# A change to a kernel

A Trainium2 kernel in Tile for eight cores. Each change is traced through the code before it is run; then its result is given, and at the end why.

## The inputs

From the reference program:

~~~python
D_MODEL = 2048
BATCH = 1
SEQ = 256
DEPTH = 1
CHUNK = 64
EPS = 1e-6
SSM_EXPAND = 2
D_INNER = SSM_EXPAND * D_MODEL
SSM_HEAD_DIM = 64
SSM_HEADS = D_INNER // SSM_HEAD_DIM
SSM_GROUPS = 8
SSM_HPG = SSM_HEADS // SSM_GROUPS
SSM_STATE = 128
SSM_CONV = 4
CONV_DIM = D_INNER + 2 * SSM_GROUPS * SSM_STATE
ATTN_HEAD_DIM = 128
ATTN_Q_HEADS = 16
ATTN_KV_HEADS = 4
ATTN_QPK = ATTN_Q_HEADS // ATTN_KV_HEADS
ATTN_SCALE = ATTN_HEAD_DIM ** -0.5
IDX_HEADS = 16
IDX_HEAD_DIM = 64
IDX_SCALE = (IDX_HEAD_DIM ** -0.5) * (IDX_HEADS ** -0.5)
TOPK_MAX = 256
Q_BLOCK = 128
N_BRANCHES = 2
D_FF = 2 * D_MODEL
FFN_CONV = 3
IN_SPLITS = (D_INNER, CONV_DIM, SSM_HEADS,
             ATTN_Q_HEADS * ATTN_HEAD_DIM, ATTN_KV_HEADS * ATTN_HEAD_DIM, ATTN_KV_HEADS * ATTN_HEAD_DIM,
             IDX_HEADS * IDX_HEAD_DIM, IDX_HEAD_DIM, IDX_HEADS,
             N_BRANCHES * D_MODEL)
D_IN_PROJ = sum(IN_SPLITS)
kernel_name = "hybrid_ssd_dsa_gated_sandwich"
~~~

The reference program's inputs, by name, type and shape, before any split over the cores:

~~~text
x: bfloat16 [1, 256, 2048]
norm_mix_pre: bfloat16 [1, 2048]
norm_mix_post: bfloat16 [1, 2048]
norm_ffn_pre: bfloat16 [1, 2048]
norm_ffn_post: bfloat16 [1, 2048]
w_in: bfloat16 [1, 2048, 18576]
b_gate: bfloat16 [1, 4096]
conv_xbc_w: bfloat16 [1, 4, 6144]
conv_xbc_b: bfloat16 [1, 6144]
dt_bias: bfloat16 [1, 64]
a_log: bfloat16 [1, 64]
d_skip: bfloat16 [1, 64]
ssm_norm: bfloat16 [1, 4096]
w_ssm_out: bfloat16 [1, 4096, 2048]
w_attn_out: bfloat16 [1, 2048, 2048]
w_mix_out: bfloat16 [1, 2048, 2048]
w_up: bfloat16 [1, 2048, 8192]
conv_ffn_w: bfloat16 [1, 3, 8192]
conv_ffn_b: bfloat16 [1, 8192]
w_down: bfloat16 [1, 4096, 2048]
~~~

## The kernel

This version passes the check below. Parts that the changes do not touch are left out, as marked.

~~~python
from concourse import mybir
import concourse.bass as bass
BF = mybir.dt.bfloat16
F32 = mybir.dt.float32
ALU = mybir.AluOpType
AF = mybir.ActivationFunctionType
AX = mybir.AxisListType
G = [list(range(8))]
EPS = 1e-6
NEG = -1e30
GONE = -3e38
SCALE = 128 ** -0.5
O_Z, O_X, O_B, O_C, O_DT = 0, 4096, 8192, 9216, 10240
O_Q, O_K, O_V = 10304, 12352, 12864
O_QI, O_KI, O_WI, O_G = 13376, 14400, 14464, 14480
def input_shard_spec():
    return {}
def exchange(tc, out, in_, pattern, kind, sizes=None, stream=None):
    kw = {kind: pattern}
    if sizes:
        kw["sizes"] = sizes
    with tc.collective(replica_groups=G, shared_outs=[out], sems=1, stream=stream) as cc:
        (recv,) = cc.sems
        inc = cc.remote_dma_broadcast_einops(out, in_, remote_sem=recv, **kw)
        cc.wait_inc(recv, inc, acquire=[out])
def kernel(tc, ins, outs):
    nc = tc.nc
    out = outs[0]
    V, S, P, T = nc.vector, nc.scalar, nc.gpsimd, nc.tensor
# ... lines 30 to 35 left out
    ):
        def ps(shape=(128, 2, 256), dt=F32, name="ps"):
            return pp.tile(list(shape), dt, name=name, tag="ps")
        def wt(name):
            return wp.tile([128, 16, 256], BF, name=name, tag="w")
        def tmp(name):
            return wk.tile([128, 256], F32, name=name, tag="f1", bufs=6)
        def b8(name, shape=(128, 16, 256)):
            return big.tile(list(shape), BF, name=name, tag="b8", bufs=5)
        last = []
        def dma(out, in_):
            return nc.sync.dma_start(out=out, in_=in_)
        def after(d, ins):
            tc.add_manual_dep(d.ins, ins.ins.name, mybir.DependencyInfo(mybir.DependencyClass.Sync, mybir.DependencyReason.DATA),
                              reason="an exchange goes first")
        def load(out, in_, ahead=2):
            d = dma(out=out, in_=in_)
            if len(last) >= ahead + 3:
                tc.add_manual_dep(d.ins, last[-ahead].ins.name, mybir.DependencyInfo(mybir.DependencyClass.Sync, mybir.DependencyReason.DATA),
                                  reason="bounded load queue")
            last.append(d)
        pid = nc.sync.partition_id()
        w_in = ins["w_in"][0]
        rows_pre = cst.tile([16, 128], BF, name="rows_pre")
        dma(out=rows_pre[:], in_=ins["norm_mix_pre"][0].rearrange("(k p) -> k p", p=128))
        x_sb = b8("x_sb", (128, 2, 2048))
        for tt in range(2):
            for hf in range(2):
                dma(out=x_sb[:, tt, hf * 1024:(hf + 1) * 1024],
                    in_=ins["x"][0, tt * 128:(tt + 1) * 128, hf * 1024:(hf + 1) * 1024])
        def wcols(dst, lo, n, lo2=None):
            load(out=dst, in_=w_in[:, bass.ds(lo, n)].rearrange("(k p) c -> p k c", p=128))
        def wrows(name, src, k0):
            t = wt(name)
            load(out=t[:], in_=src[k0 * 128:(k0 + 16) * 128, bass.ds(pid * 256, 256)].rearrange("(k p) c -> p k c", p=128))
            return t
        cxw = cst.tile([8, 6, 128], BF, name="cxw")
        cfw = cst.tile([8, 8, 128], BF, name="cfw")
        bgr = cst.tile([2, 256], BF, name="bgr")
        prow = cst.tile([24, 128], BF, name="prow")
        dtb = cst.tile([128, 1], BF, name="dtb")
        alog = cst.tile([128, 1], BF, name="alog")
        dsk = cst.tile([128, 4], BF, name="dsk")
        adm = cst.tile([32, 256], F32, name="adm")
        admt = nc.inline_tensor(_admissible(), name="adm_table")
        x_own = cst.tile([128, 2, 256], BF, name="x_own")
# ... lines 82 to 86 left out
        def flat(ap):
            return ap.rearrange("p a b -> p (a b)")
        def rows(lo, n, src):
            return lambda: dma(out=prow[lo:lo + n, :], in_=src.rearrange("(t p) -> t p", p=128))
# ... lines 91 to 115 left out
        def few(n):
            for _ in range(min(n, len(small))):
                small.pop(0)()
# ... lines 119 to 157 left out
        xfin = cst.tile([128, 2, 256], BF, name="xfin")
        gfin = cst.tile([128, 256], BF, name="gfin")
        dma(out=xfin[:], in_=ins["x"][0].rearrange("(T q) (b f) -> (q b) T f", T=2, b=8)[bass.ds(pid * 128, 128)])
        dma(out=gfin[:], in_=ins["norm_ffn_post"][0].rearrange("(b f) -> b f", b=8).unsqueeze(0).to_broadcast([16, 8, 256]))
        wu, wd = [], []
        def load_up(j, hf, behind=None):
            t = wt(f"wu{j}{hf}")
            load(out=t[:], in_=ins["w_up"][0, :, bass.ds(pid * 512 + 4096 * hf + 256 * j, 256)].rearrange("(k p) c -> p k c", p=128))
            if behind is not None:
                after(last[-1], behind)
            wu.append(t)
        def load_down(j, behind=None):
            t = wp.tile([128, 2, 2048], BF, name=f"wd{j}", tag="w")
            load(out=t[:], in_=ins["w_down"][0, bass.ds(pid * 512 + 256 * j, 256), :].rearrange("(k p) c -> p k c", p=128))
            if behind is not None:
                after(last[-1], behind)
            wd.append(t)
        load_up(0, 0)
        idb = cst.tile([128, 128], BF, name="idb")
        P.memset(idb[:], 1.0)
        P.affine_select(out=idb[:], in_=idb[:], pattern=[[-1, 128]], compare_op=ALU.is_equal, fill=0.0, base=0, channel_multiplier=1)
        mhalf = cst.tile([128, 2], F32, name="mhalf")
        P.memset(mhalf[:], -0.5)
        warm = cst.tile([128, 2], F32, name="warm")
        S.activation(out=warm[:], in_=mhalf[:], func=AF.Tanh)
        with tc.manual_schedule(engines={mybir.EngineType.PE}):
            def rsqrt2(ms, name):
                r = cst.tile([128, 2], F32, name=name)
                P.tensor_tensor(out=r[:], in0=ms, in1=mhalf[:], op=ALU.pow)
                return r
            def bcast_rows(rs, tts=(0, 1)):
                n, lo = len(tts), tts[0]
                h = wk.tile([128, 2], BF, name="bch")
                l = wk.tile([128, 2], F32, name="bcl")
                hf = wk.tile([128, 2], F32, name="bchf")
                P.tensor_copy(h[:, 0:n], rs[:, lo:lo + n])
                P.tensor_copy(hf[:, 0:n], h[:, 0:n])
                P.tensor_tensor(out=l[:, 0:n], in0=rs[:, lo:lo + n], in1=hf[:, 0:n], op=ALU.subtract)
                dgs = []
                for c in range(n):
                    for m, v in enumerate((hf, l)):
                        dg = wk.tile([128, 128], BF, name="dg", bufs=4)
                        V.tensor_scalar(out=dg[:], in0=idb[:], scalar1=v[:, c:c + 1], scalar2=None, op0=ALU.mult)
                        dgs.append(dg)
                return dgs
            def bcast_cols(dgs, name):
                p = ps((128, len(dgs) * 64), F32, name)
                for i, dg in enumerate(dgs):
                    T.matmul(p[:, (i // 2) * 128:(i // 2 + 1) * 128], lhsT=onesm[:], rhs=dg[:], start=(i % 2 == 0), stop=(i % 2 == 1))
                return p
            def bcast(rs, name):
                return bcast_cols(bcast_rows(rs), name)
            with tc.manual_schedule(engines={mybir.EngineType.DVE, mybir.EngineType.Activation, mybir.EngineType.Pool}):
                sqp = cst.tile([128, 2, 4], F32, name="sqp")
                msx = cst.tile([128, 2], F32, name="msx")
                rsx = cst.tile([128, 2], F32, name="rsx")
                gpre = cst.tile([128, 16], F32, name="gpre")
# ... lines 215 to 221 left out
                junks = [big.tile([128, 2048], BF, name="junk", tag="b4", bufs=4) for _ in range(2)]
                def sq_act(tt, lo, hi, c):
                    S.activation(out=junks[tt][:, lo:hi], in_=x_sb[:, tt, lo:hi], func=AF.Square, accum_out=sqp[:, tt, c:c + 1])
                def sq_dve(tt, lo, hi, c):
                    V.scalar_tensor_tensor(out=junks[tt][:, lo:hi], in0=x_sb[:, tt, lo:hi], scalar=1.0, in1=x_sb[:, tt, lo:hi],
                                           op0=ALU.mult, op1=ALU.mult, accum_out=sqp[:, tt, c:c + 1])
                def scale_rows(tt):
                    V.tensor_reduce(out=msx[:, tt:tt + 1], in_=sqp[:, tt, :], axis=AX.X, op=ALU.add)
                    V.tensor_scalar(out=msx[:, tt:tt + 1], in0=msx[:, tt:tt + 1], scalar1=1.0 / 2048, scalar2=EPS, op0=ALU.mult, op1=ALU.add)
                    P.tensor_tensor(out=rsx[:, tt:tt + 1], in0=msx[:, tt:tt + 1], in1=mhalf[:, 0:1], op=ALU.pow)
                def xs_half(tt, hf):
                    V.tensor_scalar(out=xs[:, tt, hf * 1024:(hf + 1) * 1024], in0=x_sb[:, tt, hf * 1024:(hf + 1) * 1024],
                                    scalar1=rsx[:, tt:tt + 1], scalar2=None, op0=ALU.mult)
                def turn(tt):
                    for b in range(8):
                        if tt == 0:
                            tps.append(ps((128, 2, 256), BF, "tpx"))
                        for k in range(2):
                            T.transpose(tps[b][:, k, tt * 128:(tt + 1) * 128], xs[:, tt, (2 * b + k) * 128:(2 * b + k + 1) * 128], idb[:])
# ... lines 241 to 262 left out
                idf = cst.tile([128, 128], F32, name="idf")
                P.tensor_copy(idf[:], idb[:])
                onesm = cst.tile([128, 128], BF, name="onesm")
                P.memset(onesm[:], 1.0)
                onesb = cst.tile([128, 1], BF, name="onesb")
                P.memset(onesb[:], 1.0)
                sel4 = cst.tile([128, 32], F32, name="sel4")
# ... lines 270 to 273 left out
                selp = cst.tile([32, 224], BF, name="selp")
                P.memset(selp[:], 1.0)
                P.affine_select(out=selp[:], in_=selp[:], pattern=[[-1, 224]], compare_op=ALU.is_equal, fill=0.0, base=96, channel_multiplier=1)
                selh = cst.tile([128, 8, 128], BF, name="selh")
# ... lines 278 to 282 left out
                ntri = cst.tile([128, 128], BF, name="ntri")
                P.memset(ntri[:], 0.0)
                P.affine_select(out=ntri[:], in_=ntri[:], pattern=[[1, 128]], compare_op=ALU.is_ge, fill=NEG, base=0, channel_multiplier=-1)
                e16 = cst.tile([16, 16, 8], F32, name="e16")
                P.memset(e16[:], 1.0)
                P.affine_select(out=e16[:], in_=e16[:], pattern=[[1, 16], [0, 8]], compare_op=ALU.is_equal, fill=0.0, base=0, channel_multiplier=-1)
                csk = cst.tile([72, 256], BF, name="csk")
                P.memset(csk[:], 0.0)
            def proj(w, name, cts=(0, 1)):
                p = ps(name=name)
                for ct in cts:
                    for k in range(16):
                        T.matmul(p[:, ct, :], lhsT=w[:, k, ct * 128:(ct + 1) * 128], rhs=xT[:, k, :], start=(k == 0), stop=(k == 15))
                return p
            xc = cst.tile([128, 6, 256], BF, name="xc")
            cx = cst.tile([128, 6, 8], F32, name="cx")
            accs = {}
            zg = cst.tile([128, 4, 256], BF, name="zg")
            def conv_first(p, pt):
                for ct in range(2):
                    t = pt * 2 + ct
                    accs[t] = tmp("acc")
                    S.activation(out=accs[t][:], in_=p[:, ct, :], func=AF.Identity, scale=cx[:, t, 3:4], bias=cx[:, t, 4:5])
            def conv_taps(p, pt):
                def one(i, ct):
                    t, d = pt * 2 + ct, 3 - i
                    V.scalar_tensor_tensor(out=accs[t][:, d:256], in0=p[:, ct, 0:256 - d], scalar=cx[:, t, i:i + 1], in1=accs[t][:, d:256],
                                           op0=ALU.mult, op1=ALU.add)
                return [(lambda i=i, ct=ct: one(i, ct)) for i in (2, 1, 0) for ct in range(2)]
            ths = {}
            def conv_tanh(pt):
                for ct in range(2):
                    t = pt * 2 + ct
                    ths[t] = tmp("th")
                    S.activation(out=ths[t][:], in_=accs[t][:], func=AF.Tanh)
            def conv_out(pt):
                def one(t):
                    V.scalar_tensor_tensor(out=xc[:, t, :], in0=ths[t][:], scalar=1.0, in1=accs[t][:], op0=ALU.add, op1=ALU.mult)
                return [(lambda t=t: one(t)) for t in (2 * pt, 2 * pt + 1)]
            zth = {}
            def z_tanh(p, i):
                for ct in range(2):
                    zth[i, ct] = tmp("thz")
                    S.activation(out=zth[i, ct][:], in_=p[:, ct, :], func=AF.Tanh, scale=0.5)
            def z_out(p, i):
                def one(ct):
                    V.scalar_tensor_tensor(out=zg[:, 2 * i + ct, :], in0=zth[i, ct][:], scalar=1.0, in1=p[:, ct, :], op0=ALU.add, op1=ALU.mult)
                return [(lambda ct=ct: one(ct)) for ct in range(2)]
            def half(p, w, ct, ks=range(16)):
                for k in ks:
                    T.matmul(p[:, ct, :], lhsT=w[:, k, ct * 128:(ct + 1) * 128], rhs=xT[:, k, :], start=(k == 0), stop=(k == 15))
            with tc.manual_schedule(engines={mybir.EngineType.DVE, mybir.EngineType.Activation}):
# ... lines 335 to 344 left out
                L = slice(64, 72)
                sm = cst.tile([128, 4], F32, name="sm")
# ... lines 347 to 349 left out
                qs = cst.tile([128, 8, 32], BF, name="qs", tag="c1", bufs=6)
                qw = cst.tile([2, 8, 32], BF, name="qw")
                S.activation(out=qs[:], in_=p0[:, 0, :].rearrange("p (s t) -> p s t", s=8), func=AF.Copy)
                V.tensor_copy(qw[:], p0[96:98, 1, :].rearrange("p (s t) -> p s t", s=8))
                qr = cst.tile([128, 8, 32], BF, name="qr", tag="c1", bufs=6)
                qwr = cst.tile([2, 8, 32], BF, name="qwr")
# ... lines 356 to 362 left out
                kk = cst.tile([128, 256], BF, name="kk")
# ... lines 364 to 366 left out
                dtv = cst.tile([128, 256], F32, name="dtv")
# ... lines 368 to 375 left out
                csf = cst.tile([128, 256], F32, name="csf")
                V.tensor_tensor_scan(out=csf[L, :], data0=adt[L, :], data1=adt[L, :], initial=0.0, op0=ALU.add, op1=ALU.bypass)
                hi = cst.tile([128, 2, 256], BF, name="hi", tag="c1", bufs=6)
# ... lines 379 to 402 left out
                wcol = cst.tile([128, 4], F32, name="wcol")
                V.tensor_copy(wcol[:], pw[:])
                rr = []
                for h in range(2):
                    r = cst.tile([128, 2, 256], F32, name="rr", tag="c2", bufs=4)
# ... lines 408 to 425 left out
                work = cst.tile([32, 256], F32, name="work")
                V.tensor_tensor(out=work[:], in0=psc[:], in1=adm[:], op=ALU.add)
                mx = cst.tile([32, 8], F32, name="mx")
                def topk(n):
                    V.max(out=mx[:], in_=work[:])
                    if fill:
                        fill.pop(0)()
                    V.match_replace(out=work[:], in_to_replace=mx[:], in_values=work[:], imm_value=GONE)
                    if fill:
                        fill.pop(0)()
# ... lines 436 to 444 left out
                ncs = cst.tile([128, 2, 8], F32, name="ncs")
                dtT = cst.tile([128, 2, 8], F32, name="dtT")
                E = big.tile([128, 8, 384], BF, name="E", tag="s6", bufs=2)
                def decay(h):
                    p = ps((128, 384), F32, "pe")
                    T.matmul(p[:, 0:256], lhsT=selh[0:72, h, :], rhs=csk[:], start=True, stop=False)
                    T.matmul(p[:, 256:384], lhsT=selh[0:72, h, :], rhs=csk[:, 128:256], start=False, stop=False)
                    T.matmul(p[:, 0:128], lhsT=idb[:], rhs=ntri[:], start=False, stop=False)
                    T.matmul(p[:, 256:384], lhsT=idb[:], rhs=ntri[:], start=False, stop=True)
                    S.activation(out=E[:, h, 0:256], in_=p[:, 0:256], func=AF.Exp, bias=ncs[:, 0, h:h + 1])
                    S.activation(out=E[:, h, 256:384], in_=p[:, 256:384], func=AF.Exp, bias=ncs[:, 1, h:h + 1])
# ... lines 456 to 461 left out
                xdt = cst.tile([128, 2, 8, 64], BF, name="xdt", tag="c2", bufs=4)
                def x_turn(st):
                    p = ps((128, 8, 64), BF, "pxt")
                    for j in range(4):
                        T.transpose(p[:, 2 * j:2 * j + 2, :].rearrange("p a b -> p (a b)"), xc[:, 2 + j, st * 128:(st + 1) * 128], idb[:])
                    return lambda: V.tensor_tensor(out=xdt[:, st], in0=p[:], in1=dtT[:, st, :].unsqueeze(2).to_broadcast([128, 8, 64]), op=ALU.mult)
# ... lines 468 to 470 left out
                cbm = cst.tile([128, 384], BF, name="cbm")
# ... lines 472 to 476 left out
                M = big.tile([128, 8, 384], BF, name="M", tag="s6", bufs=2)
                def cbe(q):
                    return lambda: V.tensor_tensor(out=M[:, 2 * q:2 * q + 2, :], in0=E[:, 2 * q:2 * q + 2, :],
                                                   in1=cbm[:].unsqueeze(1).to_broadcast([128, 2, 384]), op=ALU.mult)
# ... lines 481 to 489 left out
                mneg = cst.tile([32, 256], BF, name="mneg")
                V.tensor_scalar(out=mneg[:], in0=work[:], scalar1=-2e38, scalar2=NEG, op0=ALU.is_gt, op1=ALU.mult)
                mall = big.tile([32, 8, 256], BF, name="mall", tag="b4", bufs=4)
# ... lines 493 to 501 left out
                dskf = cst.tile([128, 4], F32, name="dskf")
# ... lines 503 to 507 left out
                prm = cst.tile([128, 24], F32, name="prm")
                V.tensor_copy(prm[:], pp2[:, 0:24])
                bgh = cst.tile([128, 2, 2], F32, name="bgh")
# ... lines 511 to 514 left out
                cf = cst.tile([128, 8, 8], F32, name="cf")
                V.tensor_copy(cf[:], pcf[:])
                qT = cst.tile([128, 2, 256], BF, name="qT", tag="c1", bufs=6)
                p6 = ps(name="p6")
                half(p6, w6, 0)
                yz = cst.tile([128, 4, 256], F32, name="yz")
                sq = cst.tile([128, 4, 256], BF, name="sq", tag="c2", bufs=4)
                for j in range(4):
                    p = ps((128, 256), F32, "py")
# ... lines 524 to 538 left out
                msg = cst.tile([128, 2], F32, name="msg")
# ... lines 540 to 546 left out
                kT = cst.tile([128, 256], BF, name="kT")
                vv = cst.tile([128, 2, 128], BF, name="vv")
                prg = bcast(rsg, "prg")
                ys = cst.tile([128, 4, 256], BF, name="ys", tag="c2", bufs=4)
# ... lines 551 to 560 left out
                gt = cst.tile([128, 2, 2, 256], BF, name="gt")
                def gate(b, p):
                    for ct in range(2):
                        S.activation(out=gt[:, b, ct, :], in_=p[:, ct, :], func=AF.Tanh, scale=0.5, bias=bgh[:, ct, b:b + 1])
                aT = cst.tile([128, 2, 256], BF, name="aT", tag="c1", bufs=6)
                stt = cst.tile([128, 4, 3], F32, name="stt")
# ... lines 567 to 578 left out
                for q in range(4):
                    n, s, p = 128 * (q % 2 + 1), stt[:, q, :], pls[q]
                    pe = wk.tile([128, 256], BF, name="pexp", bufs=4)
# ... lines 582 to 588 left out
                for h in range(2):
                    ptp = ps((128, 3, 128), BF, "ptp")
                    pT = wk.tile([128, 3, 128], BF, name="pT")
# ... lines 592 to 613 left out
                xo = cst.tile([128, 2, 256], BF, name="xo", tag="c1", bufs=6)
# ... lines 615 to 620 left out
            with tc.manual_schedule(engines={mybir.EngineType.DVE, mybir.EngineType.Activation}):
                xg2 = b8("xg2", (128, 2, 16, 128))
                def turn_x(tt):
                    tp2 = [ps((128, 8, 128), BF, "tpx2") for b in range(2)]
                    for b in range(2):
                        for k in range(8):
                            T.transpose(tp2[b][:, k, :], x_sb[:, tt, (8 * b + k) * 128:(8 * b + k + 1) * 128], idb[:])
                    def dve(lo):
                        V.tensor_tensor(out=xg2[:, tt, lo:lo + 4, :], in0=tp2[0][:, lo:lo + 4],
                                        in1=prm[:, R_G2 + lo:R_G2 + lo + 4].unsqueeze(2).to_broadcast([128, 4, 128]), op=ALU.mult)
                    def act(k):
                        k += 8
                        S.activation(out=xg2[:, tt, k, :], in_=tp2[k // 8][:, k % 8, :], func=AF.Identity, scale=prm[:, R_G2 + k:R_G2 + 1 + k])
                    return dve, act
                ggp = cst.tile([128, 2], F32, name="ggp")
                V.scalar_tensor_tensor(out=ggp[:], in0=prm[:, R_GP:R_GP + 2], scalar=0.5, in1=prm[:, R_G2O:R_G2O + 2], op0=ALU.mult, op1=ALU.mult)
                gph = cst.tile([128, 2], F32, name="gph")
                V.tensor_scalar(out=gph[:], in0=prm[:, R_GP:R_GP + 2], scalar1=0.5, scalar2=None, op0=ALU.mult)
                stv = cst.tile([128, 2, 3], BF, name="stv")
# ... lines 640 to 642 left out
                epsv = cst.tile([128, 3], F32, name="epsv")
                V.memset(epsv[:], 0.0)
                V.memset(epsv[:, 0:1], EPS / 8)
                carry = cst.tile([128, 4, 2, 2], F32, name="carry")
                V.memset(carry[:], 0.0)
                def tk(tt):
                    return slice(tt * 128, (tt + 1) * 128)
                def two(ap):
                    return ap.rearrange("p (a b) -> p a b", a=2)
                mg = []
                def merge(tt):
                    p = ps((128, 2, 128), F32, "psm")
                    for ct in range(2):
                        for n, (i, r, j) in enumerate((i, r, j) for i in range(2) for r in range(8) for j in range(2)):
                            k = 4 * r + 2 * i + j
                            T.matmul(p[:, ct, :], lhsT=ws[k // 16][:, k % 16, ct * 128:(ct + 1) * 128],
                                     rhs=yall[i][:, r, j * 256 + tt * 128:j * 256 + tt * 128 + 128], start=(n == 0), stop=(n == 31))
                    m2 = tmp("m2")
                    V.scalar_tensor_tensor(out=two(m2[:]), in0=gt[:, 0, :, tk(tt)], scalar=1.0, in1=p[:], op0=ALU.add, op1=ALU.mult)
                    pa = ps((128, 2, 128), F32, "pa")
                    for ct in range(2):
                        for k in range(16):
                            T.matmul(pa[:, ct, :], lhsT=wa[:, k, ct * 128:(ct + 1) * 128],
                                     rhs=aall[:, k // 2, (k % 2) * 256 + tt * 128:(k % 2) * 256 + tt * 128 + 128], start=(k == 0), stop=(k == 15))
                    m1 = tmp("m1")
                    V.scalar_tensor_tensor(out=two(m1[:]), in0=gt[:, 1, :, tk(tt)], scalar=1.0, in1=pa[:], op0=ALU.add, op1=ALU.mult)
                    mm = wk.tile([128, 256], BF, name="mm")
                    m = V.tensor_tensor(out=mm[:], in0=m1[:], in1=m2[:], op=ALU.add)
                    mga = big.tile([128, 8, 256], BF, name="mga", tag="b4", bufs=4)
                    exchange(tc, mga[:], mm[:], "R p f -> S p R f", "repeat", stream=f"m{tt}")
                    mg.append(mga)
                    return m
                pm, moa, sa = [], [], []
                moe = cst.tile([128, 2, 256], F32, name="moe", tag="c2", bufs=4)
                mosq = cst.tile([128, 2, 256], BF, name="mosq", tag="c1", bufs=6)
                moxm = cst.tile([128, 2, 256], BF, name="moxm", tag="c1", bufs=6)
                s3 = cst.tile([128, 2, 3], F32, name="s3")
                su = cst.tile([128, 2, 3], F32, name="su")
                rs1 = cst.tile([128, 2], F32, name="rs1")
                rs2 = cst.tile([128, 2], F32, name="rs2")
                t2 = cst.tile([128, 2], F32, name="t2")
                r1b = cst.tile([128, 256], BF, name="r1b")
                r2b = cst.tile([128, 256], F32, name="r2b")
                def mix(tt, ct):
                    if ct == 0:
                        pm.append(ps((128, 2, 128), F32, f"pm{tt}"))
                    for k in range(16):
                        T.matmul(pm[tt][:, ct, :], lhsT=wm[:, k, ct * 128:(ct + 1) * 128],
                                 rhs=mg[tt][:, k // 2, (k % 2) * 128:(k % 2) * 128 + 128], start=(k == 0), stop=(k == 15))
                def mo_parts(tt):
                    S.activation(out=mosq[:, :, tk(tt)], in_=pm[tt][:], func=AF.Square, scale=0.5 * 2048 ** -0.5)
                    V.scalar_tensor_tensor(out=moxm[:, :, tk(tt)], in0=pm[tt][:], scalar=0.5 / 2048, in1=xo[:, :, tk(tt)], op0=ALU.mult, op1=ALU.mult)
                def mo_sums(tt):
                    p = ps((128, 3), F32, "ps1")
                    for ct in range(2):
                        T.matmul(p[:, 0:2], lhsT=mosq[:, ct, tk(tt)], rhs=stv[:, ct, 0:2], start=(ct == 0), stop=(ct == 1))
                    for ct in range(2):
                        T.matmul(p[:, 2:3], lhsT=moxm[:, ct, tk(tt)], rhs=stv[:, ct, 2:3], start=(ct == 0), stop=(ct == 1))
                    return p
                def mo_stats(tt, p):
                    d = V.tensor_tensor(out=s3[:, tt, :], in0=p[:], in1=epsv[:], op=ALU.add)
                    sa.append(cst.tile([128, 8, 3], F32, name=f"sa{tt}"))
                    exchange(tc, sa[tt][:], s3[:, tt, :], "R p f -> S p R f", "repeat", stream=f"st{tt}")
                    return d
                def mo_gather(tt, behind=None):
                    mog = wk.tile([128, 2, 128], BF, name="mog")
                    if tt == 0:
                        V.tensor_tensor(out=mog[:], in0=pm[tt][:], in1=ggp[:].unsqueeze(2).to_broadcast([128, 2, 128]), op=ALU.mult)
                    else:
                        for ct in range(2):
                            a = S.activation(out=mog[:, ct, :], in_=pm[tt][:, ct, :], func=AF.Identity, scale=ggp[:, ct:ct + 1])
                            after(a, behind)
                    moa.append(big.tile([128, 8, 256], BF, name="moa", tag="b4", bufs=4))
                    exchange(tc, moa[tt][:], mog[:].rearrange("p a b -> p (a b)"), "R p f -> S p R f", "repeat", stream=f"g{tt}")
                def mo_keep(tt):
                    for ct in range(2):
                        S.activation(out=moe[:, ct, tk(tt)], in_=pm[tt][:, ct, :], func=AF.Identity, scale=gph[:, ct:ct + 1])
                def scale1(tt):
                    V.tensor_reduce(out=su[:, tt, :], in_=sa[tt][:].rearrange("p r f -> p f r"), axis=AX.X, op=ALU.add)
                    P.tensor_tensor(out=rs1[:, tt:tt + 1], in0=su[:, tt, 0:1], in1=mhalf[:, 0:1], op=ALU.pow)
                def scale1_rows(tt):
                    dgb = wk.tile([128, 128], BF, name="dgb")
                    V.tensor_scalar(out=dgb[:], in0=idb[:], scalar1=rs1[:, tt:tt + 1], scalar2=None, op0=ALU.mult)
                    p = ps((128, 128), F32, "pr1")
                    T.matmul(p[:], lhsT=onesm[:], rhs=dgb[:], start=True, stop=True)
                    V.tensor_copy(r1b[:, tk(tt)], p[:])
                def scale2(tt):
                    o, r = t2[:, tt:tt + 1], rs1[:, tt:tt + 1]
                    V.tensor_tensor(out=o, in0=su[:, tt, 1:2], in1=r, op=ALU.mult)
                    V.scalar_tensor_tensor(out=o, in0=su[:, tt, 2:3], scalar=2.0, in1=o, op0=ALU.mult, op1=ALU.add)
                    V.scalar_tensor_tensor(out=o, in0=o, scalar=r, in1=msx[:, tt:tt + 1], op0=ALU.mult, op1=ALU.add)
                    P.tensor_tensor(out=rs2[:, tt:tt + 1], in0=o, in1=mhalf[:, 0:1], op=ALU.pow)
                def scale2_rows(tt, dgs):
                    p = bcast_cols(dgs, "prs2")
                    S.activation(out=r2b[:, tk(tt)], in_=p[:], func=AF.Copy)
                h2 = b8("h2", (128, 2, 16, 128))
                def residual(tt, lo, n, V=V):
                    o, m = h2[:, tt, lo:lo + n, :], moa[tt][:].rearrange("p r (c t) -> p (r c) t", c=2)[:, lo:lo + n, :]
                    V.tensor_tensor(out=o, in0=m, in1=r1b[:, tk(tt)].unsqueeze(1).to_broadcast([128, n, 128]), op=ALU.mult)
                    V.tensor_tensor(out=o, in0=o, in1=xg2[:, tt, lo:lo + n, :], op=ALU.add)
                act = cst.tile([128, 4, 256], BF, name="act", tag="c2", bufs=4)
                pu, us, ua, ge = {}, {}, {}, {}
                def up(tt, j, ks, hfs=(0, 1)):
                    if (tt, j) not in pu:
                        pu[tt, j] = ps((128, 2, 128), F32, f"pu{tt}{j}")
                    for hf in hfs:
                        for k in ks:
                            T.matmul(pu[tt, j][:, hf, :], lhsT=wu[(j // 2) * 2 + hf][:, k, (j % 2) * 128:(j % 2) * 128 + 128], rhs=h2[:, tt, k, :],
                                     start=(k == 0 and hf == 0), stop=(k == 15 and hf == 1))
                def conv_in(tt, j):
                    u = us[tt, j] = wk.tile([128, 2, 130], F32, name="u", bufs=4)
                    S.activation(out=u[:, :, 0:2], in_=carry[:, j], func=AF.Copy)
                    V.tensor_tensor(out=u[:, :, 2:130], in0=pu[tt, j][:], in1=r2b[:, tk(tt)].unsqueeze(1).to_broadcast([128, 2, 128]), op=ALU.mult)
                    a = ua[tt, j] = tmp("ua")
                    for hf in range(2):
                        t = 4 * hf + j
                        S.activation(out=a[:, tk(hf)], in_=u[:, hf, 2:130], func=AF.Identity, scale=cf[:, t, 2:3], bias=cf[:, t, 3:4])
                    if tt == 0:
                        S.activation(out=carry[:, j], in_=u[:, :, 128:130], func=AF.Copy)
                def conv_taps2(tt, j):
                    u, a = us[tt, j], ua[tt, j]
                    for i in (1, 0):
                        V.scalar_tensor_tensor(out=a[:, 0:128], in0=u[:, 0, i:128 + i], scalar=cf[:, j, i:i + 1], in1=a[:, 0:128], op0=ALU.mult, op1=ALU.add)
                    if (tt, j) == (1, 3):
                        for i in (1, 0):
                            V.scalar_tensor_tensor(out=a[:, 128:256], in0=u[:, 1, i:128 + i], scalar=cf[:, 4 + j, i:i + 1], in1=a[:, 128:256], op0=ALU.mult, op1=ALU.add)
                    m = tmp("ma") if (tt, j) != (1, 3) else None
                    for i in (1, 0) if m is not None else ():
                        P.tensor_tensor(out=m[:, tk(i)], in0=u[:, 1, i:128 + i], in1=cf[:, 4 + j, i:i + 1].to_broadcast([128, 128]), op=ALU.mult)
                        P.tensor_tensor(out=a[:, 128:256], in0=m[:, tk(i)], in1=a[:, 128:256], op=ALU.add)
                    ge[tt, j] = tmp("ge")
                    S.activation(out=ge[tt, j][:, 0:128], in_=a[:, 0:128], func=AF.Gelu_apprx_tanh)
                def glu(tt, j):
                    V.tensor_tensor(out=act[:, j, tk(tt)], in0=ge[tt, j][:, 0:128], in1=ua[tt, j][:, 128:256], op=ALU.mult)
                mlast = merge(0)
                load_up(1, 1, mlast)
                fd, fa = turn_x(0)
                fd(0)
                fd(4)
                for k in range(8):
                    fa(k)
                merge(1)
                mix(0, 0)
                mix(0, 1)
                mo_parts(0)
                fd, fa = turn_x(1)
                mo_stats(0, mo_sums(0))
                mo_gather(0)
                for k in range(4):
                    fa(k)
                mix(1, 0)
                scale1(0)
                fd(0)
                mix(1, 1)
                pwm = ps((128, 128), F32, "pwm")
                def keep_warm(n):
                    for _ in range(n):
                        T.matmul(pwm[:], lhsT=idb[:], rhs=idb[:], start=True, stop=True)
                scale1_rows(0)
                keep_warm(12)
                residual(0, 0, 1)
                residual(0, 1, 1)
                mo_parts(1)
                for k in (-4, -3, -2, -1, 4, 5, 6, 7):
                    fa(k)
                mo_keep(0)
                residual(0, 2, 2)
                for j in range(4):
                    up(0, j, (0,))
                slast = mo_stats(1, mo_sums(1))
                mo_gather(1, slast)
                load_down(0, slast)
                load_down(1)
                for j in range(4):
                    up(0, j, (1,))
                residual(0, 4, 4)
                residual(0, 12, 4, P)
                mo_keep(1)
                residual(0, 8, 4)
                scale2(0)
                for k in range(2, 8):
                    for j in range(4):
                        up(0, j, (k,))
                scale1(1)
                dgs = bcast_rows(rs2, (0,))
                scale2_rows(0, dgs)
                scale1_rows(1)
                scale2(1)
                for j in range(2):
                    up(0, j, range(8, 16))
                residual(1, 0, 4)
                residual(1, 12, 4, P)
                residual(1, 4, 4)
                conv_in(0, 0)
                dgs = bcast_rows(rs2, (1,))
                residual(1, 8, 4)
                conv_in(0, 1)
                for j in range(2, 4):
                    up(0, j, range(8, 16))
                conv_taps2(0, 0)
                conv_in(0, 2)
                conv_taps2(0, 1)
                conv_in(0, 3)
                for k in range(16):
                    for j in range(2):
                        up(1, j, (k,))
                scale2_rows(1, dgs)
                conv_taps2(0, 2)
                glu(0, 0)
                conv_taps2(0, 3)
                glu(0, 1)
                conv_in(1, 0)
                conv_in(1, 1)
                glu(0, 2)
                conv_taps2(1, 0)
                glu(0, 3)
                conv_taps2(1, 1)
                up(1, 2, range(16))
                conv_in(1, 2)
                glu(1, 0)
                conv_taps2(1, 2)
                glu(1, 1)
                up(1, 3, range(16))
                conv_in(1, 3)
                conv_taps2(1, 3)
                glu(1, 2)
                glu(1, 3)
                d1T = cst.tile([128, 2, 256], BF, name="d1T", tag="c1", bufs=6)
                V.tensor_tensor(out=d1T[:], in0=moe[:], in1=r1b[:].unsqueeze(1).to_broadcast([128, 2, 256]), op=ALU.mult)
                pb16 = ps((128, 128), F32, "pb16")
                T.matmul(pb16[:], lhsT=e16[:].rearrange("p a b -> p (a b)"), rhs=e16[:].rearrange("p a b -> p (a b)"), start=True, stop=True)
                b16 = cst.tile([128, 128], F32, name="b16")
                V.tensor_copy(b16[:], pb16[:])
                x1 = cst.tile([128, 2, 256], F32, name="x1", tag="c2", bufs=4)
                def shares():
                    tp4 = ps((128, 2, 256), BF, "tp4")
                    for tt in range(2):
                        for ct in range(2):
                            T.transpose(tp4[:, tt, ct * 128:(ct + 1) * 128], d1T[:, ct, tt * 128:(tt + 1) * 128], idb[:])
                    d1 = cst.tile([128, 2, 256], BF, name="d1", tag="c1", bufs=6)
                    S.activation(out=d1[:], in_=tp4[:], func=AF.Copy)
                    d1r = cst.tile([128, 2, 256], BF, name="d1r", tag="c1", bufs=6)
                    exchange(tc, d1r[:].rearrange("p a b -> p (a b)"), d1[:].rearrange("p a b -> p (a b)"), "R (S t) f -> S (t R) f", "rearrange",
                             sizes={"t": 16}, stream="d")
                    return d1r
                recs = []
                def down(p, tt, j, n):
                    T.matmul(p[:], lhsT=act[:, j, tt * 128:(tt + 1) * 128], rhs=wd[j // 2][:, j % 2, n * 512:(n + 1) * 512],
                             start=(j == 0), stop=(j == 3))
                for tt in range(2):
                    part = big.tile([128, 2048], BF, name="part", tag="b4", bufs=4)
                    rec = big.tile([128, 8, 256], BF, name="rec", tag="b4", bufs=4)
                    pds = [ps((128, 512), F32, "pd") for _ in range(4)]
                    for n in range(4):
                        if tt == 0 and n == 2:
                            d1r = shares()
                        for j in range(4):
                            down(pds[n], tt, j, n)
                        if n % 2 == 0:
                            V.tensor_copy(part[:, n * 512:(n + 1) * 512], pds[n][:])
                        else:
                            S.activation(out=part[:, n * 512:(n + 1) * 512], in_=pds[n][:], func=AF.Copy)
                    exchange(tc, rec[:], part[:], "R (S t) (b f) -> S (t b) R f", "rearrange", sizes={"b": 8, "t": 16}, stream=f"r{tt}")
                    recs.append(rec)
                V.tensor_tensor(out=x1[:], in0=d1r[:], in1=xfin[:], op=ALU.add)
                evs = []
                for tt in range(2):
                    rec = recs[tt]
                    pf = ps((128, 256), F32, "pf")
                    for r in range(8):
                        T.matmul(pf[:], lhsT=idb[:], rhs=rec[:, r, :], start=(r == 0), stop=(r == 7))
                    junk2 = tmp("junk2")
                    ssf = wk.tile([128, 1], F32, name="ssf")
                    S.activation(out=junk2[:], in_=pf[:], func=AF.Square, scale=2048 ** -0.5, accum_out=ssf[:])
                    pfs = ps((128, 1), F32, "pfs")
                    T.matmul(pfs[:], lhsT=b16[:], rhs=ssf[:], start=True, stop=True)
                    msf = wk.tile([128, 1], F32, name="msf")
                    V.tensor_scalar(out=msf[:], in0=pfs[:], scalar1=EPS, scalar2=None, op0=ALU.add)
                    rsf = wk.tile([128, 1], F32, name="rsf")
                    P.tensor_tensor(out=rsf[:], in0=msf[:], in1=mhalf[:, 0:1], op=ALU.pow)
                    fo = tmp("fo")
                    V.tensor_tensor(out=fo[:], in0=pf[:], in1=gfin[:], op=ALU.mult)
                    ob = wk.tile([128, 256], BF, name="ob")
                    olast = V.scalar_tensor_tensor(out=ob[:], in0=fo[:], scalar=rsf[:], in1=x1[:, tt, :], op0=ALU.mult, op1=ALU.add)
                    ev = big.tile([128, 8, 256], BF, name="ev", tag="b4", bufs=4)
                    exchange(tc, ev[:], ob[:], "R p f -> S p R f", "repeat", stream=f"e{tt}")
                    evs.append((ev, olast))
                for tt in range(2):
                    ev = evs[tt][0]
# ... lines 932 to 934 left out
def _admissible():
    import numpy as np
    t = np.zeros((8, 256), dtype=np.float32)
    for c in range(8):
        t[c, (c // 2 + 1) * 64:] = NEG
    return t
~~~

## The check

Each version is built for the chip and then run in the instruction-level simulator with its race detector on. The run must end, and the outputs must be finite and agree with the reference within bounds. A version can fail by a data race, a semaphore race, a deadlock, NaN or inf, wrong values, a read of memory that it has not written, or a refusal by the build. The simulator fills memory that was never written with NaN and refuses most reads of bytes that still belong to an earlier tile. Tile gives a tile its slot at its first write; tiles of one tag take their slots in the order in which the code first writes them, while other ready work may be reordered; a deadlock over slots is found when the kernel is built. The race detector takes semaphore waits and drains, with what follows from them, as order. Queue order serves between TensorE's matmuls and transposes, except in the row-tile case below; on another engine it does not order a compute instruction's write after an earlier compute instruction's read, whatever the distance. It also counts as data races, when nothing orders them, two engines on one PSUM bank and 32-partition quadrant, reads included; two matmuls from different row tiles of one tiling mode into one bank and quadrant; and two Pool instructions in which different Q7 cores both read or both write the same 16 partitions, the cores being counted from each operand's start partition. A wait on an engine's compute instruction covers its earlier compute instructions. Most reads of SBUF or PSUM bytes last written under another tensor's name are refused, padding included.

## Change 1, to the kernel above

~~~diff
--- before.py
+++ after.py
@@ -704,6 +704,7 @@
                     sa.append(cst.tile([128, 8, 3], F32, name=f"sa{tt}"))
                     exchange(tc, sa[tt][:], s3[:, tt, :], "R p f -> S p R f", "repeat", stream=f"st{tt}")
                     return d
+                last_mog = []
                 def mo_gather(tt, behind=None):
                     mog = wk.tile([128, 2, 128], BF, name="mog")
                     if tt == 0:
@@ -712,6 +713,7 @@
                         for ct in range(2):
                             a = S.activation(out=mog[:, ct, :], in_=pm[tt][:, ct, :], func=AF.Identity, scale=ggp[:, ct:ct + 1])
                             after(a, behind)
+                    last_mog.append(a if tt else None)
                     moa.append(big.tile([128, 8, 256], BF, name="moa", tag="b4", bufs=4))
                     exchange(tc, moa[tt][:], mog[:].rearrange("p a b -> p (a b)"), "R p f -> S p R f", "repeat", stream=f"g{tt}")
                 def mo_keep(tt):
@@ -803,15 +805,17 @@
                 residual(0, 0, 1)
                 residual(0, 1, 1)
                 mo_parts(1)
-                for k in (-4, -3, -2, -1, 4, 5, 6, 7):
+                for k in (-4, -3, -2, -1):
                     fa(k)
-                mo_keep(0)
                 residual(0, 2, 2)
                 for j in range(4):
                     up(0, j, (0,))
                 slast = mo_stats(1, mo_sums(1))
                 mo_gather(1, slast)
-                load_down(0, slast)
+                for k in range(4, 8):
+                    fa(k)
+                mo_keep(0)
+                load_down(0, last_mog[1])
                 load_down(1)
                 for j in range(4):
                     up(0, j, (1,))
@@ -819,17 +823,17 @@
                 residual(0, 12, 4, P)
                 mo_keep(1)
                 residual(0, 8, 4)
+                scale1(1)
                 scale2(0)
                 for k in range(2, 8):
                     for j in range(4):
                         up(0, j, (k,))
-                scale1(1)
+                scale1_rows(1)
                 dgs = bcast_rows(rs2, (0,))
+                scale2(1)
+                up(0, 0, range(8, 16))
                 scale2_rows(0, dgs)
-                scale1_rows(1)
-                scale2(1)
-                for j in range(2):
-                    up(0, j, range(8, 16))
+                up(0, 1, range(8, 16))
                 residual(1, 0, 4)
                 residual(1, 12, 4, P)
                 residual(1, 4, 4)
@@ -847,24 +851,24 @@
                     for j in range(2):
                         up(1, j, (k,))
                 scale2_rows(1, dgs)
+                up(1, 2, range(16))
                 conv_taps2(0, 2)
-                glu(0, 0)
                 conv_taps2(0, 3)
-                glu(0, 1)
                 conv_in(1, 0)
                 conv_in(1, 1)
+                glu(0, 0)
+                glu(0, 1)
+                conv_taps2(1, 0)
+                conv_in(1, 2)
                 glu(0, 2)
-                conv_taps2(1, 0)
+                conv_taps2(1, 1)
                 glu(0, 3)
-                conv_taps2(1, 1)
-                up(1, 2, range(16))
-                conv_in(1, 2)
-                glu(1, 0)
-                conv_taps2(1, 2)
-                glu(1, 1)
                 up(1, 3, range(16))
                 conv_in(1, 3)
+                conv_taps2(1, 2)
+                glu(1, 0)
                 conv_taps2(1, 3)
+                glu(1, 1)
                 glu(1, 2)
                 glu(1, 3)
                 d1T = cst.tile([128, 2, 256], BF, name="d1T", tag="c1", bufs=6)
@@ -894,7 +898,7 @@
                     rec = big.tile([128, 8, 256], BF, name="rec", tag="b4", bufs=4)
                     pds = [ps((128, 512), F32, "pd") for _ in range(4)]
                     for n in range(4):
-                        if tt == 0 and n == 2:
+                        if tt == 1 and n == 1:
                             d1r = shares()
                         for j in range(4):
                             down(pds[n], tt, j, n)
~~~

### Trace

1. The hunks in order:
 - `last_mog = []` is added, and `mo_gather` appends `a if tt else None`. No buffer changes.
 - `fa(4..7)` and `mo_keep(0)` move behind `mo_gather(1, slast)`. This touches PSUM tiles `tp2[1]` and `pm[0]`, and the `xg2` and `moe` writes. `load_down(0, …)` now waits on `last_mog[1]`.
 - `scale1(1)`, `scale1_rows(1)` and `scale2(1)` move up, and `up(0, 0, 8..15)` goes ahead of `scale2_rows(0)`. This touches the `ps` tag, `su`, `rs1`, `rs2`, `t2` and `r1b`.
 - `up(1, 2)` moves up, and the `glu` calls move behind later `conv_in` calls. This touches tags `ps`, `u` (4 bufs) and `f1` (6 bufs: `ua`, `ma`, `ge`).
 - `shares()` moves from `tt == 0, n == 2` to `tt == 1, n == 1`. This touches `tp4`, `d1`, `d1r` and stream `d`.

2. `last_mog`: at tt=0 the expression yields `None` without evaluating `a`. At tt=1 `a` is the second ScalarE write of `mog`. `last_mog[1]` exists when `load_down(0, last_mog[1])` runs, so the load waits on a ScalarE instruction. That instruction waits on `slast`, which needs `ps1` and no `wd` data. No loop forms here.

3. Do the PSUM slots suffice with `tp2[1]` and `pm0` held longer? `turn` keeps eight `tps` tiles live over both tt, so `ps` has 8 slots. At `mo_sums(1)` the live tiles are `tp2[1]`, `pm0`, `pm1` and `pu00..pu03`, seven in all, and `ps1` is the eighth. `pwm` ends after `keep_warm(12)`. `pr1` ends with its `V.tensor_copy`. `tp2[0]` ends with `fd(0)` and the fourth moved-up `fa(-1)`, which waits for no later matmul. The count is exactly 8, so it fits.

4. `fa(4..7)` writes `xg2[:, 1, 12..15]`. Its first reader is `residual(1, 12, 4, P)`, much later. `mo_keep(0)` writes `moe`, first read by `d1T`. Both are still written before their reads.

5. The scale hunk. `scale1(1)` writes `su[:, 1]` and `rs1[:, 1]`, and `scale2(0)` uses column 0.
 `scale1_rows(1)` has rs1 column 1 from Pool before `dgb`. `r1b[:, 128:256]` is written before `residual(1, 0, 4)`.
 TensorE order is now `up(0, *, 2..7)`, `pr1`, `up(0, 0, 8..15)`, `prs2`, `up(0, 1, 8..15)`. On VectorE the copy of `pr1` waits for matmuls that need only h2 chunks 2..7 of tt=0, already emitted. `dg` has 4 slots and each call takes 2. No cycle.

6. Accumulation flags in `up`: `start` is set only at k=0, hf=0. On trn2 that clears the bits of the whole bank (the Trainium skill, PSUM page), so the first hf=1 matmul overwrites. `up(1, 2, range(16))` runs hf 0 fully, then hf 1, and each `pu` has its own bank. By then `pu00..03` are released by `conv_in(0, 0..3)`, so `pu12` finds a slot.

7. `shares()`: `d1T` is written before the loop. `tp4` is first written after `pds[0]` of tt=1, when the tt=0 banks drain independently. `d1r` is bound before `V.tensor_tensor(out=x1[:], in0=d1r[:], …)`. The order of `c1` tiles is unchanged. That closes it.

8. The `f1` slots by hand. `conv_in(0, 0)` and `(0, 1)` take `ua00`, `ua01`. `conv_taps2(0, 0)` takes `ma00`, `ge00`; `ma00` is freed after Pool. Then come `ua02`, `ma01` (freed), `ge01` and `ua03`. The held tiles are `ua00, ua01, ua02, ua03, ge00, ge01`: six of six. `ua` and `ge` are freed only by `glu`, which reads both.

9. `conv_taps2(0, 2)` next needs `ma02` (first write by Pool) and `ge02` (first write by ScalarE). With six of six held, both wait for `glu(0, 0)`, which frees `ua00` and `ge00`. In the old order `glu(0, 0)` followed the two VectorE taps directly, and those taps need no new slot.

10. The new VectorE order is: taps (0,2), taps (0,3), the `u10` multiply of `conv_in(1, 0)`, the `u11` multiply of `conv_in(1, 1)`, and only then `glu(0, 0)`. ScalarE order is: Gelu into `ge02`, Gelu into `ge03`, then `S.activation(out=u[:, :, 0:2], in_=carry[:, j], func=AF.Copy)` for `u10`. Both engines are inside `tc.manual_schedule(engines={…DVE, …Activation})`, so neither queue lets a later instruction pass.

11. Question: can the `u10` multiply run before the ScalarE copy? A tile gets its slot at its first write, and the first write of `u10` in the code is that copy. The VectorE line `V.tensor_tensor(out=u[:, :, 2:130], …)` comes second.
 If it follows the copy, this ring exists: `ge02` waits for `glu(0, 0)`, which is behind the `u10` multiply, which waits for the copy, which is behind `ge02`.
 The bytes written differ: the copy covers elements 0, 1, 130 and 131, and the multiply 2..129 and 132..259. Only a scheduler that lets the second writer claim the slot, with exact strided overlap, could run the `u10` multiply ahead of the copy. The extents interleave (0..131 against 2..259), so an interval comparison gives a dependency too.

12. The `u` slots themselves are not the obstacle: `u00` and `u01` are released once taps (0,0) and (0,1) finish, since `ma00` and `ma01` had slots. `r2b[:, 128:256]` is copied on ScalarE before `ge02`, so that input arrives.

13. The same shape recurs. After `glu(0, 0)` and `glu(0, 1)`, the held tiles are `ua02, ua03, ge02, ge03, ua10, ua11`: six again. `conv_taps2(1, 0)` needs `ma10` and `ge10`, which wait for `glu(0, 2)`. That sits behind the `u12` multiply of `conv_in(1, 2)`, which closes a ring only if that multiply waits for its ScalarE copy, which is behind `ge10`.
 The end differs: `conv_in(1, 3)` comes after `glu(0, 3)`, so `ua13` fits. `ma12` then waits for `glu(1, 0)`, and only the (1,2) taps stand ahead of that, needing no new slot.

14. Weighing. Races, flags, operands and reads before writes show nothing in the changed places. The one serious matter is the `f1` ring of steps 9 to 11, met first at `ge02` and perhaps again at `ge10`, which a build would find as a slot deadlock. It hinges on whether the `u10` and `u11` multiplies may both go ahead of the ScalarE copy into `u10`; the code's writing order speaks against it. The forecast is a deadlock, with moderate confidence.

Verdict before the run: it deadlocks (chance of passing: 40 in 100).

### Result

The version deadlocked.

~~~text
concourse.bass_interp.DeadlockException: Deadlock detected!
Tile ma_1907 (needed by I-1908, InstTensorTensor from kernel.py::773) is waiting for a slot of tag 'f1' of pool 'wk' (bufs=6); all of that tag's slots are held by ge_1777, ge_1793, ua_1715, ua_1734, ua_1782, ua_1798.
If the tiles on a line above must be live at the same time, raise bufs= for their tag or give some of them another tag.
Core 0, ins I-1909, InstTensorTensor from kernel.py::774 deadlocked waiting for instruction I-1908, InstTensorTensor from kernel.py::773 to complete in instruction I-1909
Core 0, ins I-1911, InstTensorTensor from kernel.py::774 deadlocked waiting for instruction I-1909, InstTensorTensor from kernel.py::774 to complete in instruction I-1911
Core 0, ins I-1911, InstTensorTensor from kernel.py::774 deadlocked waiting for instruction I-1910, InstTensorTensor from kernel.py::773 to complete in instruction I-1911
Core 0, ins I-1913, InstActivation from kernel.py::776 deadlocked waiting for instruction I-1908, InstTensorTensor from kernel.py::773 to start in instruction I-1913
Core 0, ins I-1917, InstTensorTensor from kernel.py::773 deadlocked waiting for instruction I-1913, InstActivation from kernel.py::776 to start in instruction I-1917
Core 0, ins I-1919, InstTensorTensor from kernel.py::773 deadlocked waiting for instruction I-1913, InstActivation from kernel.py::776 to start in instruction I-1919
Core 0, ins I-1920, InstTensorTensor from kernel.py::774 deadlocked waiting for instruction I-1918, InstTensorTensor from kernel.py::774 to complete in instruction I-1920
Core 0, ins I-1922, InstActivation from kernels/t
~~~

## Trying a fix

Steps 8 to 11 found it: the six holders match step 8, `ma_1907` is `ma02`, and I-1913 on line 776 is the Gelu into `ge02`. The message is cut. Glus (0,0) and (0,1) must free slots sooner; `glu(0, 2)` is moved too, against step 13's possible ring.

~~~diff
--- before.py
+++ after.py
@@ -854,12 +854,12 @@
                 up(1, 2, range(16))
                 conv_taps2(0, 2)
+                glu(0, 0)
                 conv_taps2(0, 3)
                 conv_in(1, 0)
+                glu(0, 1)
                 conv_in(1, 1)
-                glu(0, 0)
-                glu(0, 1)
                 conv_taps2(1, 0)
+                glu(0, 2)
                 conv_in(1, 2)
-                glu(0, 2)
                 conv_taps2(1, 1)
                 glu(0, 3)
~~~

`glu(0, 0)` leaves four held, so `ma02`, `ge02`, `ma03` and `ge03` fit. `ua10` waits for `glu(0, 1)`, which follows only the `u10` multiply, and `ua11` is the sixth. `glu(0, 2)` makes room for `ma10`, `ge10` and `ua12`; `glu(0, 3)` and `glu(1, 0)` serve the rest. The count reaches six without a ring. The main risk is a second fault behind this one, perhaps from the moved `shares()`, whose slots appear sufficient. Chance of passing: 86 in 100.

The patched version passed the check.

The run confirms that the patched order builds and passes; it was not run on a chip. The patch cures the fault. The (0, 3) taps and the `u10` and `u11` multiplies lose their lead over `glu(0, 0)`, `u11` over `glu(0, 1)`, and `u12` over `glu(0, 2)`. "Must" is too strong: more `bufs`, or another tag for some of the tiles, would serve, if space allows. "Follows only the `u10` multiply" omits the (0,3) taps. No run tested the `glu(0, 2)` move alone.

## Why change 1 failed

The rule comes from the code and the stated slot behaviour: a tile takes its slot at first write, in code order per tag, and `manual_schedule` keeps VectorE and ScalarE in written order. An instruction that frees a slot must therefore not stand behind one that waits for it. In the passing kernel `glu(0, 0)` directly followed the taps of `conv_taps2(0, 2)`, which need no new slot. In change 1 `ma02` waits for `glu(0, 0)`, the Gelu into `ge02` waits for `ma02` to take its slot first, the ScalarE copy into `u10` is behind that Gelu, and the `u11` multiply, which by the code order of the `u` tiles waits for the copy, is ahead of `glu(0, 0)`.

On a chip. The build stops while the instructions are being ordered, so no program exists and nothing reaches a chip.

The trace in hindsight. Steps 8 to 11 decided it: six of six slots held, and `glu(0, 0)` behind `conv_in(1, 0)` and `conv_in(1, 1)`. Step 14 is false where it says the ring is "met first at `ge02`": the starved tile is `ma02`, and the Gelu waits behind it. By the same order `ma10`, not `ge10`, would be the first tile starved in the second ring, if there is one. Step 3 is loose where it calls `fa(-1)` "moved-up": `fa(-4)` to `fa(-1)` stay where they were, and `fa(4)` to `fa(7)` move down. The slot counts recount correctly.

Step 3's "`ps` has 8 slots" was inferred, since the pool line is left out. Step 11's doubt, whether the second writers of the `u` tiles might go ahead, is settled only so far: an escape for both `u10` and `u11` would have let `glu(0, 0)` run. Step 13's second ring, if there is one, was never reached by a run; the patched version lacks it, with `glu(0, 2)` ahead of `conv_in(1, 2)`.

To carry over. When a consumer that frees slots is moved later on a manually ordered engine, list the live tiles of its tag at each new first write, and check that nothing ahead of the freeing instruction depends on an instruction still waiting for one of those slots.
